# A change to a kernel

A Trainium2 kernel in Tile for eight cores. Each change is traced through the code before it is run; then its result is given, and at the end why.

## The inputs

From the reference program:

~~~python
D_MODEL = 1024
BATCH = 1
SEQ = 1024
DEPTH = 1
HEAD_DIM = 64
FOX_HEADS = 8
DIL_GROUPS = ((128, 1), (512, 4), (2048, 16))
DIL_HEADS_PER_GROUP = 4
DIL_HEADS = DIL_HEADS_PER_GROUP * len(DIL_GROUPS)
D_FF = 4 * D_MODEL
ROPE_THETA = 500000.0
ROPE_DIM = HEAD_DIM // 4
Q_BLOCK = 128
EPS = 1e-6
NEG_INF = -1e30
FOX_W = FOX_HEADS * HEAD_DIM
DIL_W = DIL_HEADS * HEAD_DIM
DIL_OUT_W = DIL_HEADS_PER_GROUP * HEAD_DIM
IN_SPLIT_SIZES = (FOX_W, FOX_W, FOX_W, FOX_HEADS, DIL_W, DIL_W, DIL_W, D_MODEL, D_MODEL)
D_IN = sum(IN_SPLIT_SIZES)
kernel_name = 'hybrid_fox_dilated_gated_block'
_drawn_inputs = setup_float32
def setup_float32(seed: int = 0) -> dict:
    key = jax.random.key(0)
    ks = jax.random.split(key, 12)
    f32 = jnp.float32
    def nrm(k, shape, fan_in):
        return jax.random.normal(k, shape, f32) * (fan_in ** -0.5)
    return {
        'x': jax.random.normal(ks[0], (BATCH, SEQ, D_MODEL), f32),
        'norm_attn_g': 1.0 + 0.02 * jax.random.normal(ks[1], (DEPTH, D_MODEL), f32),
        'w_in': nrm(ks[2], (DEPTH, D_MODEL, D_IN), D_MODEL),
        'b_forget': 2.0 + 0.5 * jax.random.normal(ks[3], (DEPTH, FOX_HEADS), f32),
        'w_branch_a': nrm(ks[4], (DEPTH, FOX_W, D_MODEL), FOX_W),
        'w_branch_b': nrm(ks[5], (DEPTH, DIL_OUT_W, D_MODEL), DIL_OUT_W),
        'w_out': nrm(ks[6], (DEPTH, D_MODEL, D_MODEL), D_MODEL),
        'norm_mlp_g': 1.0 + 0.02 * jax.random.normal(ks[7], (DEPTH, D_MODEL), f32),
        'w_up': nrm(ks[8], (DEPTH, D_MODEL, D_FF), D_MODEL),
        'w_down': nrm(ks[9], (DEPTH, D_FF, D_MODEL), D_FF),
        'norm_final_g': 1.0 + 0.02 * jax.random.normal(ks[10], (D_MODEL,), f32),
    }
def setup_float32(seed=0):
    import zlib
    import numpy as np
    out = dict(_drawn_inputs(seed))
    spreads = {}
    factors = {'norm_attn_g': 6.822, 'norm_mlp_g': 8.932, 'norm_final_g': 8.483}
    for name, (base, spread) in spreads.items():
        noise = np.random.default_rng([zlib.crc32(name.encode()), seed]).standard_normal(out[name].shape)
        drawn = base * np.exp(spread * noise) if base else spread * noise
        out[name] = __import__('jax').numpy.asarray(drawn.astype(out[name].dtype))
    for name, factor in factors.items():
        out[name] = (out[name] * factor).astype(out[name].dtype)
    return out
def setup_inputs():
    return {k: jnp.asarray(v).astype(jnp.bfloat16) for k, v in setup_float32(0).items()}
~~~

## The kernel

This version passes the check below.

~~~python
import numpy as np
import concourse.bass as bass
from concourse import mybir
F32 = mybir.dt.float32
BF16 = mybir.dt.bfloat16
F16 = mybir.dt.float16
ACT = mybir.ActivationFunctionType
ALU = mybir.AluOpType
AX = mybir.AxisListType
NEG = -1.0e30
EPS = 1e-6
NW = 15
GROUPS = [list(range(8))]
def input_shard_spec():
    return {"x": (None, ("core_a", "core_b", "hbm"), None)}
def _np_bf16():
    import ml_dtypes
    return ml_dtypes.bfloat16
def _tables():
    i = np.arange(128)
    tau = np.where(i < 64, 2 * i, 2 * (i - 64) + 1)
    m = np.arange(128)
    out = {}
    out["ident"] = np.eye(128)
    ok = tau[None, :] <= tau[:, None]
    out["fS"] = np.where(ok, 0, NEG)
    out["fT"] = np.where(ok.T, 0, NEG)
    d = m[:, None] - m[None, :]
    g2 = [np.where((d % 8 == 0) & (d + 128 * j >= 0), 0, NEG) for j in (3, 2, 1, 0)]
    g1 = [np.where((d % 2 == 0) & (d + 128 * j >= 0) & (d + 128 * j <= 256), 0, NEG) for j in (0, 1, 2)]
    MS, MT = [], []
    for p in range(2):
        g0 = {}
        for e in (-1, 0, 1):
            diff = (2 * m + p)[:, None] - (128 * e + tau)[None, :]
            g0[e] = np.where((diff >= 0) & (diff <= 128), 0, NEG)
        blocks = g2 + [g0[0], g0[1], g1[0], g1[1], g0[-1], g1[2]]
        MS.append(np.concatenate(blocks, 1))
        MT.append(np.concatenate([b.T for b in blocks], 1))
    out["MS"] = np.stack(MS)
    out["MT"] = np.stack(MT)
    inv = np.power(np.float32(500000.0), -np.arange(8, dtype=np.float32) * 2.0 / 16)
    def cs(t):
        a = (t.astype(np.float32)[..., None] * inv).astype(np.float32)
        c, s_ = np.cos(a), np.sin(a)
        return np.concatenate([c, c, s_, s_], -1).astype(np.float32)
    ropeA = cs(128 * np.arange(8)[None, :] + tau[:, None]).reshape(128, 256)
    ropeB = np.stack([cs(2 * (128 * np.arange(4)[None, :] + m[:, None]) + p).reshape(128, 128) for p in range(2)])
    tri = (tau[:, None] <= tau[None, :]).astype(np.float32)
    return out, np.concatenate([tri, np.ones((128, 128), np.float32), ropeA], 1), ropeB
def kernel(tc, ins, outs):
    nc = tc.nc
    x = ins["x"]
    w_in = ins["w_in"][0].rearrange("(k p) c -> p k c", p=128)
    wa_d = ins["w_branch_a"][0].rearrange("(k p) c -> p k c", p=128)
    wb_d = ins["w_branch_b"][0].rearrange("(k p) c -> p k c", p=128)
    wo_d = ins["w_out"][0].rearrange("(k p) c -> p k c", p=128)
    wu_d = ins["w_up"][0].rearrange("(k p) c -> p k c", p=128)
    wd_d = ins["w_down"][0].rearrange("(k p) c -> p k c", p=128)
    out = outs[0]
    bf = _np_bf16()
    tabs, tri_np, ropeB_np = _tables()
    inl = {k: nc.inline_tensor(np.ascontiguousarray(v.astype(bf)), name="tb_" + k) for k, v in tabs.items()}
    inl_tri = nc.inline_tensor(np.ascontiguousarray(tri_np.astype(np.float32)), name="tb_tri")
    inl_rb = nc.inline_tensor(np.ascontiguousarray(ropeB_np), name="tb_ropeb")
    from contextlib import ExitStack
    st = ExitStack()
    with st:
        cst = st.enter_context(tc.sbuf_pool(name="cst", bufs=1))
        wk = st.enter_context(tc.sbuf_pool(name="wk", bufs=1))
        w8 = st.enter_context(tc.sbuf_pool(name="w8", bufs=NW))
        ps = st.enter_context(tc.psum_pool(name="ps", bufs=2))
        BUFS = {"s": 3, "t": 2, "v": 1, "m": 1, "g": 1}
        def P(tag, name, shape=(128, 512), dt=F32):
            return ps.tile(list(shape), dt, name=name, tag=tag, bufs=BUFS[tag])
        def slot(name, shape, dt=BF16):
            return w8.tile(list(shape), dt, name=name, tag="w")
        ld = nc.sync.dma_start
        st.enter_context(tc.manual_schedule())
        chain = []
        def after(ins, name):
            tc.add_manual_dep(ins.ins, name, mybir.DependencyInfo(mybir.DependencyClass.Sync, mybir.DependencyReason.DATA),
                              reason="pace")
        def bulk(out_, in_, gate=None):
            n = out_.shape[1] // 2
            for h in range(2):
                d = ld(out=out_[:, h * n:(h + 1) * n, :], in_=in_[:, h * n:(h + 1) * n, :])
                if len(chain) >= 2:
                    after(d, chain[-2].ins.name)
                if gate is not None:
                    after(d, gate.ins.name)
                chain.append(d)
        nc.scalar.preload_act_table_set("natural_log_exp_and_others")
        wz = wk.tile([128, 512], BF16, name="wz")
        nc.vector.memset(wz[:], 0.0)
        def warm(n):
            for i in range(n):
                pz = P("t", "pz")
                nc.tensor.matmul(pz[:], wz[:, 0:128], wz[:], start=True, stop=True)
        warm(10)
        xo = cst.tile([128, 1024], BF16, name="xo")
        xv = x[0].rearrange("(i w) d -> w i d", w=2)
        ld(out=xo[0:64, :], in_=xv[0])
        nc.scalar.dma_start(out=xo[64:128, :], in_=xv[1])
        ident = cst.tile([128, 128], BF16, name="ident")
        ld(out=ident[:], in_=inl["ident"][:, :])
        g1v = cst.tile([128, 8], BF16, name="g1v")
        nc.gpsimd.dma_start(out=g1v[:], in_=ins["norm_attn_g"][0].rearrange("(k p) -> p k", p=128))
        pid = nc.sync.partition_id()
        par = pid % 2
        hj = pid // 2
        f64 = pid * 64
        j64 = hj * 64
        QB, KB, VB = 1544, 2312, 3080
        GA = 3848
        WA = slot("WA", [128, 8, 336])
        WB = slot("WB", [128, 8, 448])
        def lw(t, c, off, n=64):
            ld(out=t[:, :, c:c + n], in_=w_in[:, :, bass.ds(off, n)], allow_slow_non_contiguous=True)
        lw(WA, 0, j64 + VB)
        lw(WA, 64, f64 + 1024)
        lw(WA, 128, j64 + KB)
        lw(WA, 192, pid + 1536, 1)
        bfor = cst.tile([128, 1], BF16, name="bfor")
        ld(out=bfor[:], in_=ins["b_forget"][0:1, bass.ds(pid, 1)].to_broadcast([128, 1]))
        hTa = slot("hTa", [128, 4096], F16)
        hTb = slot("hTb", [128, 4096], F16)
        hown = slot("hown", [128, 8, 512], F16)
        HC = [t[:, i * 2048:(i + 1) * 2048].rearrange("p (r f) -> p r f", r=8) for t in (hTa, hTb) for i in range(2)]
        def hk(k, r0, r1):
            return HC[k // 2][:, r0:r1, (k % 2) * 128:(k % 2 + 1) * 128]
        idh = cst.tile([128, 128], F16, name="idh")
        nhalf = cst.tile([128, 1], F32, name="nhalf")
        epsv = cst.tile([128, 1], F32, name="epsv")
        nc.vector.memset(nhalf[:], -0.5)
        nc.vector.memset(epsv[:], EPS)
        QK = cst.tile([128, 5632], F16, name="QK")
        qf, kf, k0 = QK[:, 0:1024], QK[:, 1024:2048], QK[:, 2048:3072]
        k1, k2 = QK[:, 3072:3584], QK[:, 3584:4096]
        qD = QK[:, 4096:5632].rearrange("p (g c) -> p g c", g=3)
        aA = cst.tile([128, 8, 216], F16, name="aA")
        aB = cst.tile([128, 4, 450], F16, name="aB")
        F4 = cst.tile([128, 8, 4], F16, name="F4")
        xrA = wk.tile([128, 8, 65], F32, name="xrA")
        xrB = wk.tile([128, 4, 5, 16], F32, name="xrB")
        zf = wk.tile([128, 8], F32, name="zf")
        one8 = wk.tile([128, 8], F32, name="one8")
        G = nc.gpsimd
        def memsets():
            G.memset(aA[:].rearrange("p r (a c) -> p r a c", a=3)[:, :, 0:2, 64:65], 1.0)
            G.memset(aB[:, :, 384:385], 1.0)
            G.memset(aB[:, :, 449:450], 1.0)
            G.memset(F4[:, :, 0:1], 64.0)
            G.memset(one8[:], 1.0)
        wd = []
        def load_wd(i, gate=None):
            n_, c = i // 4, i % 4
            t = slot("wd%d" % i, [128, 8, 512])
            bulk(t[:], wd_d[:, c * 8:(c + 1) * 8, n_ * 512:(n_ + 1) * 512], gate)
            wd.append(t)
        sq = wk.tile([128, 2], F32, name="sq")
        rs1 = wk.tile([128, 1], F32, name="rs1")
        junk = wk.tile([128, 1024], BF16, name="junk", tag="junk", bufs=2)
        jk0 = wk.tile([128, 1024], BF16, name="jk0", tag="junk", bufs=2)
        nc.scalar.activation(junk[:, 0:512], xo[:, 0:512], ACT.Square, accum_out=sq[:, 0:1])
        nc.vector.tensor_tensor_reduce(jk0[:, 0:512], xo[:, 512:1024], xo[:, 512:1024], 1.0, 0.0, ALU.mult, ALU.add, accum_out=sq[:, 1:2])
        nc.vector.tensor_scalar(sq[:, 1:2], sq[:, 1:2], 1.0 / 1024, EPS, ALU.mult, ALU.add)
        nc.scalar.activation(rs1[:], sq[:, 0:1], ACT.Ln, bias=sq[:, 1:2], scale=1.0 / 1024)
        nc.scalar.activation(rs1[:], rs1[:], ACT.Exp, scale=-0.5)
        g1f = cst.tile([128, 8], F32, name="g1f")
        nc.vector.tensor_copy(g1f[:], g1v[:])
        dg = wk.tile([128, 128], F16, name="dg")
        nc.vector.tensor_scalar(dg[:], ident[:], rs1[:], None, ALU.mult)
        hs_ = wk.tile([128, 8, 128], F16, name="hsend")
        px = [P("s", "px", (128, 4, 128)) for _ in range(2)]
        for k in (0, 1, 4, 5, 2, 3, 6, 7):
            nc.tensor.matmul(px[k // 4][:, k % 4, :], xo[:, k * 128:(k + 1) * 128], dg[:], start=True, stop=True)
        warm(6)
        for c in (0, 1):
            sent = nc.vector.tensor_tensor(hs_[:, 2 * c:2 * c + 2, :], px[0][:, 2 * c:2 * c + 2, :],
                                    g1f[:, 2 * c:2 * c + 2].unsqueeze(2).to_broadcast([128, 2, 128]), ALU.mult)
        for k in range(4, 8):
            nc.scalar.activation(hs_[:, k, :], px[1][:, k % 4, :], ACT.Copy, scale=g1f[:, k:k + 1])
        nc.vector.tensor_copy(idh[:], ident[:])
        nc.vector.memset(QK[64:128, :], 0.0)
        nc.vector.memset(QK[64:68, 0:1024], 64.0)
        nc.vector.memset(QK[64:65, 0:1024], 0.0)
        nc.vector.memset(QK[64:65, 2048:4096], 64.0)
        for c_, o_ in ((208, f64), (272, f64 + 512)):
            d = ld(out=WA[:, :, c_:c_ + 64], in_=w_in[:, :, bass.ds(o_, 64)], allow_slow_non_contiguous=True)
            after(d, sent.ins.name)
        wgb = slot("wgb", [128, 4096])
        wg = wgb[:, 0:2048].rearrange("p (k c) -> p k c", c=256)
        wb = wgb[:, 2048:4096].rearrange("p (k c) -> p k c", c=1024)
        def load_wg(gate):
            for i in range(2):
                d = ld(out=wg[:, :, i * 128:(i + 1) * 128], in_=w_in[:, :, bass.ds(pid * 128 + (GA + i * 1024), 128)])
                after(d, gate.ins.name)
        pAs = [P(t, "pA", (128, 2, 193)) for t in ("s", "t", "v", "m")]
        pqs = [P(t, "pq", (128, 4, 128)) for t in ("t", "g")]
        def evacA(j, part):
            cp = nc.scalar.copy if j % 2 == 0 else nc.vector.tensor_copy
            R = slice(2 * j, 2 * j + 2)
            if part == 0:
                cp(xrA[:, R, :], pAs[j][:, :, 128:193])
            else:
                cp(aA[:, R, :].rearrange("p r (a c) -> p r a c", a=3)[:, :, :, 0:64], pAs[j][:, :, 0:192].rearrange("p r (a c) -> p r a c", a=3))
        def chunkA(c):
            first = None
            for R in range(8):
                for k in (2 * c, 2 * c + 1):
                    i_ = nc.tensor.matmul(pAs[R // 2][:, R % 2, :], hk(k, R, R + 1)[:, 0, :], WA[:, k, 0:193],
                                          start=(k == 0 and R % 2 == 0), stop=(k == 7 and R % 2 == 1))
                    first = first or i_
                if c == 3 and R % 2 == 1:
                    evacA(R // 2, 0)
                    if R < 7:
                        evacA(R // 2, 1)
            return first
        def chunkQ(c):
            for h in range(2):
                for k in (2 * c, 2 * c + 1):
                    nc.tensor.matmul(pqs[h][:], WA[:, k, 208:336], hk(k, 4 * h, 4 * h + 4), start=(k == 0), stop=(k == 7))
        def evacQK(h):
            q_ = pqs[h][:].rearrange("p r t -> p (r t)")
            nc.scalar.mul(qf[0:64, h * 512:(h + 1) * 512], q_[0:64, :], 0.125)
            nc.vector.tensor_copy(kf[0:64, h * 512:(h + 1) * 512], q_[64:128, :])
        pv = nc.gpsimd.partition_id() % 2
        with tc.collective(replica_groups=GROUPS, shared_outs=[hTa[:], hTb[:]], sems=4) as cc:
            sems = cc.sems
            for c in range(4):
                cc.remote_dma_broadcast_einops(HC[c], hs_[:, 2 * c:2 * c + 2, :].rearrange("p k t -> p (k t)"), remote_sem=sems[c],
                                               repeat="R p f -> S p R f")
            memsets()
            for c in range(4):
                cc.wait_inc(sems[c], 16, acquire=[HC[c]])
                G.tensor_copy(hown[:, 2 * c:2 * c + 2, :].rearrange("p k (r i) -> p r k i", i=64),
                              HC[c].rearrange("p r (k t) -> p r k t", k=2)[:, :, :, bass.ds(pv * 64, 64)])
                f_ = chunkA(c)
                if c == 0:
                    load_wg(f_)
                if c >= 1:
                    chunkQ(c - 1)
            chunkQ(3)
        for i, o_ in enumerate((QB, QB + 256, QB + 512, KB + 256, KB + 512, VB + 256, VB + 512)):
            ld(out=WB[:, :, i * 64:(i + 1) * 64], in_=w_in[:, :, bass.ds(j64 + o_, 64)], allow_slow_non_contiguous=True)
        rB = cst.tile([128, 4, 32], F32, name="rB")
        ld(out=rB[:].rearrange("p a b -> p (a b)"), in_=inl_rb[bass.ds(par, 1), :, :].rearrange("o p c -> (o p) c"))
        tri = cst.tile([128, 512], F32, name="tri")
        ld(out=tri[:], in_=inl_tri[:, :])
        def rope(xr, cos, sin, o1, o2, shp, nm, lo, hi):
            A_ = wk.tile(shp, F32, name="rpA" + nm)
            B_ = wk.tile(shp, F32, name="rpB" + nm)
            G.tensor_tensor(A_[:], xr, cos, ALU.mult)
            G.tensor_tensor(B_[:], xr, sin, ALU.mult)
            G.tensor_tensor(o1, lo(A_), hi(B_), ALU.subtract)
            G.tensor_tensor(o2, hi(A_), lo(B_), ALU.add)
        def projB(b):
            pB = [None]
            def part(k0_, k1_):
                if k0_ == 0:
                    pB[0] = P("s", "pB")
                for k in range(k0_, k1_):
                    nc.tensor.matmul(pB[0][:, 0:448], hown[:, k, b * 128:(b + 1) * 128], WB[:, k, :], start=(k == 0), stop=(k == 7))
                if k1_ == 8:
                    nc.scalar.copy(aB[:, b, 0:384], pB[0][:, 0:384])
                    nc.scalar.copy(aB[:, b, 385:449], pB[0][:, 384:448])
                    nc.scalar.copy(xrB[:, b], pB[0][:, 0:320].rearrange("p (h d) -> p h d", d=64)[:, :, 0:16])
                    qk = aB[:, b, 0:320].rearrange("p (h d) -> p h d", d=64)
                    rope(xrB[:, b], rB[:, b, 0:16].unsqueeze(1).to_broadcast([128, 5, 16]),
                         rB[:, b, 16:32].unsqueeze(1).to_broadcast([128, 5, 16]),
                         qk[:, :, 0:8], qk[:, :, 8:16], [128, 5, 16], "b", lambda t: t[:, :, 0:8], lambda t: t[:, :, 8:16])
            return [lambda: part(0, 4), lambda: part(4, 8)]
        fillB = [projB(b) for b in range(4)]
        fS = cst.tile([128, 128], BF16, name="fS")
        fT = cst.tile([128, 128], BF16, name="fT")
        ld(out=fS[:], in_=inl["fS"][:, :])
        ld(out=fT[:], in_=inl["fT"][:, :])
        MS = cst.tile([128, 1280], BF16, name="MS")
        MT = cst.tile([128, 1280], BF16, name="MT")
        ld(out=MS[:], in_=inl["MS"][bass.ds(par, 1), :, :].rearrange("o p c -> (o p) c"))
        ld(out=MT[:], in_=inl["MT"][bass.ds(par, 1), :, :].rearrange("o p c -> (o p) c"))
        wa = slot("wa", [128, 4, 1024])
        bulk(wa[:], wa_d)
        bulk(wb, wb_d)
        wo = []
        for n_ in range(2):
            t = slot("wo%d" % n_, [128, 8, 512])
            bulk(t[:], wo_d[:, :, n_ * 512:(n_ + 1) * 512])
            wo.append(t)
        g2v = cst.tile([128, 8], BF16, name="g2v")
        ld(out=g2v[:], in_=ins["norm_mlp_g"][0].rearrange("(k p) -> p k", p=128))
        gfv = cst.tile([128, 1024], BF16, name="gfv")
        ld(out=gfv[:], in_=ins["norm_final_g"][:].unsqueeze(0).to_broadcast([128, 1024]))
        wu = []
        def load_wu(c, gate=None):
            t = slot("wu%d" % c, [128, 8, 512])
            bulk(t[:], wu_d[:, :, c * 512:(c + 1) * 512], gate)
            wu.append(t)
        for c in range(4):
            load_wu(c)
        load_wu(4)
        load_wu(5)
        az = wk.tile([128, 8], F32, name="az")
        nc.vector.tensor_scalar(zf[:].unsqueeze(2), xrA[:, :, 64:65], bfor[:], None, ALU.add)
        nc.vector.tensor_scalar(az[:], zf[:], -1.0, None, ALU.mult)
        nc.vector.tensor_tensor(az[:], az[:], zf[:], ALU.min)
        nc.scalar.activation(az[:], az[:], ACT.Exp)
        nc.scalar.activation(az[:], az[:], ACT.Ln, bias=1.0)
        lf = wk.tile([128, 8], F32, name="lf")
        nc.vector.scalar_tensor_tensor(lf[:], zf[:], 0.0, az[:], ALU.min, ALU.subtract)
        cs = wk.tile([128, 8], F32, name="cs")
        nc.vector.tensor_tensor_scan(cs[:], one8[:], lf[:], 0.0, ALU.mult, ALU.add)
        nc.vector.tensor_tensor(cs[:], cs[:], lf[:], ALU.subtract)
        evacA(3, 1)
        for h in range(2):
            evacQK(h)
        nc.scalar.preload_act_table_set("exp_and_others")
        rA = tri[:, 256:512].rearrange("p (r c) -> p r c", c=32)
        rope(xrA[:, :, 0:16], rA[:, :, 0:16], rA[:, :, 16:32], aA[:, :, 144:152], aA[:, :, 152:160], [128, 8, 16], "a",
             lambda t: t[:, :, 0:8], lambda t: t[:, :, 8:16])
        pF = P("m", "pF")
        nc.tensor.matmul(pF[:, 0:8], tri[:, 0:128], lf[:], start=True, stop=False)
        nc.tensor.matmul(pF[:, 0:8], tri[:, 128:256], cs[:], start=False, stop=True)
        nF = wk.tile([128, 8], F32, name="nF")
        nc.vector.tensor_scalar(nF[:], pF[:, 0:8], -1.0 / 64, None, ALU.mult)
        for i in range(3):
            nc.vector.tensor_copy(F4[:, :, 1 + i], nF[:])
            if i < 2:
                nc.vector.tensor_tensor(nF[:], nF[:], F4[:, :, 1 + i], ALU.subtract)
        gS = cst.tile([128, 8, 256], F16, name="gS")
        def gates(a, h):
            pg = [None]
            def part(k0_, k1_):
                if k0_ == 0:
                    pg[0] = P("s" if a == 0 else "g", "pg")
                for k in range(k0_, k1_):
                    nc.tensor.matmul(pg[0][:].rearrange("p (s t) -> p s t", s=4), wg[:, k, a * 128:(a + 1) * 128], hk(k, 4 * h, 4 * h + 4), start=(k == 0), stop=(k == 7))
                if k1_ == 8:
                    nc.scalar.activation(gS[:, h * 4:h * 4 + 4, a * 128:(a + 1) * 128], pg[0][:].rearrange("p (s t) -> p s t", s=4), ACT.Tanh, scale=0.5)
            return [lambda: part(0, 4), lambda: part(4, 8)]
        fill = []
        for a in range(2):
            for h in range(2):
                fill += gates(a, h)
            if a == 0:
                for f in fillB:
                    fill += f
        def run_fill(n):
            for _ in range(min(n, len(fill))):
                fill.pop(0)()
        run_fill(2)
        for h in range(2):
            pr = P("t", "pr")
            for b in range(4):
                nc.tensor.matmul(pr[64:68, b * 128:(b + 1) * 128], F4[:, h * 4 + b, :], idh[:], start=True, stop=True)
            (nc.scalar.copy if h else nc.vector.tensor_copy)(kf[64:68, h * 512:(h + 1) * 512], pr[64:68, :])
        run_fill(1)
        def trK0():
            pt0 = P("v", "pt0", (128, 1024), F16)
            for R in range(8):
                nc.tensor.transpose(pt0[0:64, R * 128:(R + 1) * 128], aA[:, R, 144:208], idh[:])
            nc.scalar.copy(k0[0:64, :], pt0[0:64, :])
        def trB1():
            pt1 = P("v", "pt1", (128, 1024), F16)
            pt3 = P("m", "pt3", (128, 1024), F16)
            for b in range(4):
                nc.tensor.transpose(pt1[:, b * 128:(b + 1) * 128], aB[:, b, 0:128], idh[:])
                nc.tensor.transpose(pt3[:, b * 128:(b + 1) * 128], aB[:, b, 128:256], idh[:])
            nc.scalar.mul(qD[0:64, 0, :], pt1[0:64, 0:512], 0.125)
            nc.scalar.mul(qD[0:64, 1, :], pt1[64:128, 0:512], 0.125)
            nc.vector.tensor_scalar(qD[0:64, 2, :], pt3[0:64, 0:512], 0.125, None, ALU.mult)
            nc.vector.tensor_copy(k1[0:64, :], pt3[64:128, 0:512])
        def trB2():
            pt2 = P("v", "pt2", (128, 1024), F16)
            for b in range(4):
                nc.tensor.transpose(pt2[0:64, b * 128:(b + 1) * 128], aB[:, b, 256:320], idh[:])
            nc.vector.tensor_copy(k2[0:64, :], pt2[0:64, 0:512])
        po_cur = {}
        oF = cst.tile([64, 1024], BF16, name="oF")
        oD = cst.tile([64, 512], BF16, name="oD")
        def put_mrow(mx, q_ap, ncol):
            negm = wk.tile([128, 1], F16, name="negm", tag="negm", bufs=4)
            if ncol == 1:
                nc.vector.tensor_scalar(negm[:], mx[:, 0:1], -1.0 / 64, None, ALU.mult)
            elif ncol == 2:
                nc.vector.tensor_scalar(negm[:], mx[:, 0:1], mx[:, 1:2], -1.0 / 64, ALU.max, ALU.mult)
            else:
                nc.vector.tensor_scalar(mx[:, 0:1], mx[:, 0:1], mx[:, 1:2], None, ALU.max)
                nc.vector.tensor_scalar(negm[:], mx[:, 0:1], mx[:, 2:3], -1.0 / 64, ALU.max, ALU.mult)
            return negm
        class Fox:
            def __init__(self, b):
                self.b = b
            def s(self):
                b = self.b
                n = 128 * (b + 1)
                mx = wk.tile([128, 4], F32, name="mx", tag="mx", bufs=4)
                nb_ = 0
                for c0 in range(0, n, 512):
                    w_ = min(512, n - c0)
                    t = P("s", "sf")
                    last = c0 + w_ == n
                    nc.tensor.matmul(t[:, 0:w_], qf[:, b * 128:(b + 1) * 128], kf[:, c0:c0 + w_], start=True, stop=not last)
                    if last:
                        nc.tensor.matmul(t[:, w_ - 128:w_], ident[:], fS[:], start=False, stop=True)
                    nc.vector.reduce_max(mx[:, nb_:nb_ + 1], t[:, 0:w_], axis=AX.X)
                    nb_ += 1
                self.negm = put_mrow(mx, None, nb_)
            def m(self):
                pm = P("m", "pm")
                nc.tensor.matmul(pm[64:65, 0:128], self.negm[:], idh[:], start=True, stop=True)
                nc.scalar.copy(qf[64:65, self.b * 128:(self.b + 1) * 128], pm[64:65, 0:128])
            def t(self):
                b = self.b
                self.p = []
                for c0 in range(0, b + 1, 4):
                    e = min(c0 + 4, b + 1)
                    t = P("t", "sTf")
                    for kt in range(c0, e):
                        o_ = t[:, (kt - c0) * 128:(kt - c0 + 1) * 128]
                        nc.tensor.matmul(o_, kf[:, kt * 128:(kt + 1) * 128], qf[:, b * 128:(b + 1) * 128], start=True, stop=kt != b)
                        if kt == b:
                            nc.tensor.matmul(o_, ident[:], fT[:], start=False, stop=True)
                    pT = wk.tile([128, 512], BF16, name="pT", tag="pT", bufs=8)
                    nc.scalar.activation(pT[:, 0:(e - c0) * 128], t[:, 0:(e - c0) * 128], ACT.Exp)
                    self.p.append(pT)
            def v(self):
                b = self.b
                po = P("v", "poF", (128, 65))
                for kt in range(b + 1):
                    nc.tensor.matmul(po[:], self.p[kt // 4][:, (kt % 4) * 128:(kt % 4 + 1) * 128], aA[:, kt, 72:137],
                                     start=(kt == 0), stop=(kt == b))
                fin_o(po, otF, b)
        otF = wk.tile([128, 8, 64], BF16, name="otF")
        otD = wk.tile([128, 4, 64], BF16, name="otD")
        def fin_o(po, ot, b):
            rc = wk.tile([128, 1], F32, name="rc1", tag="rc1", bufs=4)
            nc.vector.reciprocal(rc[:], po[:, 64:65])
            nc.vector.tensor_scalar(ot[:, b, :], po[:, 0:64], rc[:], None, ALU.mult)
        def flip_o(ot, dst, b0, b1):
            pt = P("s", "pto", (128, 1024), BF16)
            for b in range(b0, b1):
                nc.tensor.transpose(pt[0:64, (b - b0) * 128:(b - b0 + 1) * 128], ot[:, b, :], ident[:])
            nc.vector.tensor_copy(dst[:, b0 * 128:b1 * 128], pt[0:64, 0:(b1 - b0) * 128])
        class Dil:
            def __init__(self, b):
                self.b = b
                g2 = [(k2, (b - j) * 128, 2, aB[:, b - j, 385:450]) for j in range(b, -1, -1)]
                g0 = {e: (k0, (2 * b + e) * 128, 0, aA[:, 2 * b + e, 0:65]) for e in (-1, 0, 1) if 2 * b + e >= 0}
                g1 = {j: (k1, (b - j) * 128, 1, aB[:, b - j, 320:385]) for j in range(min(b, 2) + 1)}
                it = g2 + [g0[0], g0[1], g1[0]]
                if b >= 1:
                    it += [g1[1], g0[-1]]
                if b >= 2:
                    it += [g1[2]]
                self.it = it
                self.m0 = (3 - b) * 128
            def chunks(self):
                for c0 in range(0, len(self.it), 4):
                    yield c0, self.it[c0:c0 + 4]
            def s(self):
                b = self.b
                mx = wk.tile([128, 4], F32, name="mx", tag="mx", bufs=4)
                nb_ = 0
                for c0, its in self.chunks():
                    t = P("s", "sd")
                    w_ = 128 * len(its)
                    for i, (kk, ko, g, vv) in enumerate(its):
                        nc.tensor.matmul(t[:, i * 128:(i + 1) * 128], qD[:, g, b * 128:(b + 1) * 128], kk[:, ko:ko + 128], start=True, stop=True)
                    jk = wk.tile([128, 512], BF16, name="jk", tag="junk", bufs=2)
                    nc.vector.tensor_tensor_reduce(jk[:, 0:w_], t[:, 0:w_], MS[:, self.m0 + c0 * 128:self.m0 + c0 * 128 + w_], 1.0, -3.0e38,
                                                   ALU.add, ALU.max, accum_out=mx[:, nb_:nb_ + 1])
                    nb_ += 1
                self.negm = put_mrow(mx, None, nb_)
            def m(self):
                pm = P("m", "pmD")
                nc.tensor.matmul(pm[64:65, 0:128], self.negm[:], idh[:], start=True, stop=True)
                nc.scalar.copy(qD[64:65, :, self.b * 128:(self.b + 1) * 128], pm[64:65, 0:128].unsqueeze(1).to_broadcast([1, 3, 128]))
            def t(self):
                b = self.b
                self.p = []
                for c0, its in self.chunks():
                    t = P("t", "sTd")
                    w_ = 128 * len(its)
                    for i, (kk, ko, g, vv) in enumerate(its):
                        mo = self.m0 + (c0 + i) * 128
                        nc.tensor.matmul(t[:, i * 128:(i + 1) * 128], kk[:, ko:ko + 128], qD[:, g, b * 128:(b + 1) * 128],
                                         start=True, stop=False)
                        nc.tensor.matmul(t[:, i * 128:(i + 1) * 128], ident[:], MT[:, mo:mo + 128], start=False, stop=True)
                    pT = wk.tile([128, 512], BF16, name="pT", tag="pT", bufs=8)
                    nc.scalar.activation(pT[:, 0:w_], t[:, 0:w_], ACT.Exp)
                    self.p.append(pT)
            def v(self):
                b = self.b
                po = P("v", "poD", (128, 65))
                n = len(self.it)
                for i, (kk, ko, g, vv) in enumerate(self.it):
                    nc.tensor.matmul(po[:], self.p[i // 4][:, (i % 4) * 128:(i % 4 + 1) * 128], vv, start=(i == 0), stop=(i == n - 1))
                fin_o(po, otD, b)
        def a2a(dst, src):
            with tc.collective(replica_groups=GROUPS, shared_outs=[dst], sems=1) as cc:
                (recv,) = cc.sems
                cc.remote_dma_broadcast_einops(dst, src, remote_sem=recv, rearrange="R p S f -> S p R f")
                cc.wait_inc(recv, 16, acquire=[dst])
        gR = cst.tile([128, 8, 256], F16, name="gR")
        rF = cst.tile([64, 8, 128], BF16, name="rF")
        rD = cst.tile([64, 8, 64], BF16, name="rD")
        pkF = wk.tile([128, 4, 128], BF16, name="pkF")
        def pack_f():
            rFv = rF[:].rearrange("p (i a) f -> p i a f", a=2)
            nc.vector.tensor_copy(pkF[64:128], rFv[:, :, 1])
            nc.vector.tensor_copy(pkF[0:64], rFv[:, :, 0])
        items = [Fox(b) for b in range(8)] + [Dil(b) for b in (3, 2, 1, 0)]
        N_ = len(items)
        ys = []
        def ya_part(h):
            t = P("s", "ya", (128, 4, 128))
            for r in range(4):
                c = (h * 4 + r) * 128
                for k in range(4):
                    nc.tensor.matmul(t[:, r, :], wa[:, k, c:c + 128], pkF[:, k, :], start=(k == 0), stop=(k == 3))
            ys.append(t)
        id2 = cst.tile([128, 128], BF16, name="id2")
        G.tensor_scalar(id2[:], ident[:], 2.0, None, ALU.mult)
        pos = []
        def seeds():
            for h in range(2):
                t = P("t", "pw", (128, 4, 128))
                for r in range(4):
                    c = (h * 4 + r) * 128
                    nc.tensor.matmul(t[:, r, :], xo[:, c:c + 128], id2[:], start=(r == 0), stop=False)
                pos.append(t)
        pre = {5: trK0, 7: lambda: (trB1(), trB2()), 8: lambda: flip_o(otF, oF, 0, 4), 10: lambda: flip_o(otF, oF, 4, 8),
               13: lambda: flip_o(otD, oD, 1, 4)}
        for i in range(N_ + 2):
            if 1 <= i < N_ + 1:
                items[i - 1].m()
            if i < N_:
                items[i].s()
            if i in pre:
                pre[i]()
            run_fill(2 if i < 3 else 1)
            if i == 11:
                pack_f()
            if i == 12:
                ya_part(0)
            if 2 <= i:
                items[i - 2].v()
            if 1 <= i < N_ + 1:
                items[i - 1].t()
            if i == 10:
                a2a(rF[:], oF[:].rearrange("p (s f) -> p s f", s=8))
            if i == 11:
                run_fill(99)
                a2a(gR[:], gS[:])
        flip_o(otD, oD, 0, 1)
        a2a(rD[:], oD[:].rearrange("p (s f) -> p s f", s=8))
        ya_part(1)
        seeds()
        m1 = wk.tile([128, 8, 128], BF16, name="m1", tag="xt", bufs=3)
        m2 = wk.tile([128, 8, 128], BF16, name="m2", tag="xt", bufs=3)
        mixT = wk.tile([128, 8, 128], BF16, name="mixT", tag="xt", bufs=3)
        pkD = wk.tile([128, 2, 128], BF16, name="pkD")
        rDv = rD[:].rearrange("p (i a w) f -> p i a w f", a=2, w=2)
        pkDv = pkD[:].rearrange("p i (w f) -> p i w f", w=2)
        def gate(dst, h, a, t):
            hs = slice(h * 4, h * 4 + 4)
            nc.vector.scalar_tensor_tensor(dst[:, hs], gR[:, hs, a * 128:(a + 1) * 128], 1.0, t[:], ALU.add, ALU.mult)
        gate(m1, 0, 0, ys[0])
        for i in range(2):
            nc.scalar.copy(pkDv[0:64, i], rDv[:, i, 0])
            got = nc.vector.tensor_copy(pkDv[64:128, i], rDv[:, i, 1])
        gate(m1, 1, 0, ys[1])
        load_wu(6, got)
        load_wu(7, got)
        for i in range(3):
            load_wd(i)
        for h in range(2):
            t = P("s", "yb", (128, 4, 128))
            for r in range(4):
                c = (h * 4 + r) * 128
                for k in range(2):
                    nc.tensor.matmul(t[:, r, :], wb[:, k, c:c + 128], pkD[:, k, :], start=(k == 0), stop=(k == 1))
            hs = slice(h * 4, h * 4 + 4)
            gate(m2, h, 1, t)
            nc.vector.tensor_tensor(mixT[:, hs], m1[:, hs], m2[:, hs], ALU.add)
        load_wd(3)
        for kh in range(2):
            for r in range(8):
                t = pos[r // 4]
                for k in range(kh * 4, kh * 4 + 4):
                    nc.tensor.matmul(t[:, r % 4, :], wo[r // 4][:, k, (r % 4) * 128:(r % 4 + 1) * 128], mixT[:, k, :], start=False, stop=(k == 7 and r % 4 == 3))
        x1g = wk.tile([128, 8, 128], BF16, name="x1g", tag="xt", bufs=3)
        x1h = wk.tile([128, 8, 128], F16, name="x1h", tag="xt", bufs=3)
        g2h = cst.tile([128, 8], F32, name="g2h")
        nc.vector.tensor_scalar(g2h[:], g2v[:], 0.5, None, ALU.mult)
        for h in range(2):
            hs = slice(h * 4, h * 4 + 4)
            nc.vector.tensor_tensor(x1g[:, hs], pos[h][:], g2h[:, hs].unsqueeze(2).to_broadcast([128, 4, 128]), ALU.mult)
            nc.scalar.mul(x1h[:, hs], pos[h][:], 0.5)
        for i in range(4, 7):
            load_wd(i)
        uT = slot("uT", [128, 32, 128])
        x1t = wk.tile([128, 1024], F32, name="x1t", tag="f4", bufs=2)
        ss2 = wk.tile([128, 1], F32, name="ss2")
        r2 = wk.tile([128, 1], F32, name="r2")
        pus = {}
        def up(c, k0_, k1_):
            if k0_ == 0:
                pus[c] = P("s", "pu", (128, 4, 128))
            for f in range(4):
                for k in range(k0_, k1_):
                    nc.tensor.matmul(pus[c][:, f, :], wu[c][:, k, f * 128:(f + 1) * 128], x1g[:, k, :], start=(f == 0 and k == 0), stop=(f == 3 and k == 7))
        up(0, 0, 4)
        up(1, 0, 4)
        for c in range(8):
            up(c, 4 if c < 2 else 0, 8)
            pu = pus[c]
            ur = wk.tile([128, 4, 128], F32, name="ur", tag="rc", bufs=2)
            nc.scalar.activation(ur[:], pu[:], ACT.Relu)
            nc.vector.tensor_tensor(uT[:, c * 4:c * 4 + 4, :], ur[:], ur[:], ALU.mult)
            if c == 1:
                load_wd(7)
                pt = P("g", "ptx", (128, 1024), F16)
                for r in range(8):
                    nc.tensor.transpose(pt[:, r * 128:(r + 1) * 128], x1h[:, r, :], idh[:])
                nc.vector.tensor_copy(x1t[:], pt[:])
                junk = wk.tile([128, 1024], BF16, name="junk", tag="junk", bufs=2)
                nc.scalar.activation(junk[:], x1t[:], ACT.Square, accum_out=ss2[:])
                nc.vector.tensor_scalar(ss2[:], ss2[:], 1.0 / 1024, EPS, ALU.mult, ALU.add)
                nc.vector.reciprocal(r2[:], ss2[:])
        ally0 = slot("ally0", [128, 8, 512])
        ally1 = slot("ally1", [128, 8, 512])
        rall = cst.tile([128, 8, 1], F32, name="rall")
        ss3 = wk.tile([128, 3], F32, name="ss3")
        r3 = wk.tile([128, 1], F32, name="r3")
        sd = wk.tile([128, 1024], BF16, name="sd", tag="xt", bufs=3)
        x2 = wk.tile([128, 1024], F32, name="x2", tag="f4", bufs=2)
        pieces = [(0, 512), (512, 384), (896, 128)]
        a1 = ally1[:].rearrange("p r c -> p (r c)")
        dsts = [ally0[:], a1[:, 0:3072].rearrange("p (r c) -> p r c", r=8), a1[:, 3072:4096].rearrange("p (r c) -> p r c", r=8)]
        nc.scalar.preload_act_table_set("natural_log_exp_and_others")
        with tc.collective(replica_groups=GROUPS, shared_outs=[ally0[:], ally1[:], rall[:]], sems=4) as cc:
            sems = cc.sems
            for j, (c0, w_) in enumerate(pieces):
                pd = P("t", "pd")
                for f in range(32):
                    t = wd[(c0 // 512) * 4 + f // 8]
                    nc.tensor.matmul(pd[:, 0:w_], uT[:, f, :], t[:, f % 8, c0 % 512:c0 % 512 + w_], start=(f == 0), stop=(f == 31))
                nc.vector.scalar_tensor_tensor(x2[:, c0:c0 + w_], pd[:, 0:w_], r2[:], x1t[:, c0:c0 + w_], ALU.mult, ALU.add)
                junk = wk.tile([128, 1024], BF16, name="junk", tag="junk", bufs=2)
                nc.scalar.activation(junk[:, 0:w_], x2[:, c0:c0 + w_], ACT.Square, accum_out=ss3[:, j:j + 1])
                nc.vector.tensor_tensor(sd[:, c0:c0 + w_], x2[:, c0:c0 + w_], gfv[:, c0:c0 + w_], ALU.mult)
                if j == 1:
                    nc.vector.tensor_scalar(ss3[:, 0:1], ss3[:, 0:1], ss3[:, 1:2], 1.0 / 1024, ALU.add, ALU.mult)
                    nc.vector.tensor_scalar(ss3[:, 0:1], ss3[:, 0:1], EPS, None, ALU.add)
                if j == 2:
                    nc.scalar.activation(r3[:], ss3[:, 2:3], ACT.Ln, bias=ss3[:, 0:1], scale=1.0 / 1024)
                    nc.scalar.activation(r3[:], r3[:], ACT.Exp, scale=-0.5)
                cc.remote_dma_broadcast_einops(dsts[j], sd[:, c0:c0 + w_], remote_sem=sems[j], repeat="R p f -> S p R f")
            cc.remote_dma_broadcast_einops(rall[:], r3[:], remote_sem=sems[3], repeat="R p f -> S p R f")
            for j in range(3):
                cc.wait_inc(sems[j], 16, acquire=[dsts[j]])
            cc.wait_inc(sems[3], 16, acquire=[rall[:]])
        ov = out[0].rearrange("(s i w) d -> w i s d", i=64, w=2)
        ys = [slot("y0", [128, 4, 1024]), slot("y1", [128, 4, 1024])]
        done = 0
        for R in range(8):
            y = ys[R // 4][:, R % 4, :]
            rs = rall[:, R, :]
            nc.vector.tensor_scalar(y[:, 0:512], ally0[:, R, :], rs, None, ALU.mult)
            nc.scalar.activation(y[:, 512:896], dsts[1][:, R, :], ACT.Copy, scale=rs)
            nc.vector.tensor_scalar(y[:, 896:1024], dsts[2][:, R, :], rs, None, ALU.mult)
            if R in (0, 1, 3, 5, 7):
                for w in range(2):
                    (nc.gpsimd.dma_start if w else ld)(out=ov[w][:, done:R + 1, :], in_=ys[R // 4][w * 64:(w + 1) * 64, done % 4:R % 4 + 1, :])
                done = R + 1
~~~

## The check

Each version is built for the chip and then run in the instruction-level simulator with its race detector on. The run must end, and the outputs must be finite and agree with the reference within bounds. A version can fail by a data race, a semaphore race, a deadlock, NaN or inf, wrong values, a read of memory that it has not written, or a refusal by the build. The simulator fills memory that was never written with NaN and refuses most reads of bytes that still belong to an earlier tile. Tile gives a tile its slot at its first write; tiles of one tag take their slots in the order in which the code first writes them, while other ready work may be reordered; a deadlock over slots is found when the kernel is built. The race detector takes semaphore waits and drains, with what follows from them, as order. Queue order serves between TensorE's matmuls and transposes, except in the row-tile case below; on another engine it does not order a compute instruction's write after an earlier compute instruction's read, whatever the distance. It also counts as data races, when nothing orders them, two engines on one PSUM bank and 32-partition quadrant, reads included; two matmuls from different row tiles of one tiling mode into one bank and quadrant; and two Pool instructions in which different Q7 cores both read or both write the same 16 partitions, the cores being counted from each operand's start partition. A wait on an engine's compute instruction covers its earlier compute instructions. Most reads of SBUF or PSUM bytes last written under another tensor's name are refused, padding included.

## Change 1, to the kernel above

~~~diff
--- before.py
+++ after.py
@@ -175,7 +175,7 @@
         px = [P("s", "px", (128, 4, 128)) for _ in range(2)]
         for k in (0, 1, 4, 5, 2, 3, 6, 7):
             nc.tensor.matmul(px[k // 4][:, k % 4, :], xo[:, k * 128:(k + 1) * 128], dg[:], start=True, stop=True)
-        warm(6)
+        warm(14)
         for c in (0, 1):
             sent = nc.vector.tensor_tensor(hs_[:, 2 * c:2 * c + 2, :], px[0][:, 2 * c:2 * c + 2, :],
                                     g1f[:, 2 * c:2 * c + 2].unsqueeze(2).to_broadcast([128, 2, 128]), ALU.mult)
@@ -239,9 +239,8 @@
                 f_ = chunkA(c)
                 if c == 0:
                     load_wg(f_)
-                if c >= 1:
-                    chunkQ(c - 1)
-            chunkQ(3)
+            chunkQ(0)
+            chunkQ(1)
         for i, o_ in enumerate((QB, QB + 256, QB + 512, KB + 256, KB + 512, VB + 256, VB + 512)):
             ld(out=WB[:, :, i * 64:(i + 1) * 64], in_=w_in[:, :, bass.ds(j64 + o_, 64)], allow_slow_non_contiguous=True)
         rB = cst.tile([128, 4, 32], F32, name="rB")
@@ -312,14 +311,7 @@
         cs = wk.tile([128, 8], F32, name="cs")
         nc.vector.tensor_tensor_scan(cs[:], one8[:], lf[:], 0.0, ALU.mult, ALU.add)
         nc.vector.tensor_tensor(cs[:], cs[:], lf[:], ALU.subtract)
-        evacA(3, 1)
-        for h in range(2):
-            evacQK(h)
-        nc.scalar.preload_act_table_set("exp_and_others")
-        rA = tri[:, 256:512].rearrange("p (r c) -> p r c", c=32)
-        rope(xrA[:, :, 0:16], rA[:, :, 0:16], rA[:, :, 16:32], aA[:, :, 144:152], aA[:, :, 152:160], [128, 8, 16], "a",
-             lambda t: t[:, :, 0:8], lambda t: t[:, :, 8:16])
-        pF = P("m", "pF")
+        pF = P("s", "pF")
         nc.tensor.matmul(pF[:, 0:8], tri[:, 0:128], lf[:], start=True, stop=False)
         nc.tensor.matmul(pF[:, 0:8], tri[:, 128:256], cs[:], start=False, stop=True)
         nF = wk.tile([128, 8], F32, name="nF")
@@ -328,6 +320,15 @@
             nc.vector.tensor_copy(F4[:, :, 1 + i], nF[:])
             if i < 2:
                 nc.vector.tensor_tensor(nF[:], nF[:], F4[:, :, 1 + i], ALU.subtract)
+        chunkQ(2)
+        chunkQ(3)
+        evacA(3, 1)
+        for h in range(2):
+            evacQK(h)
+        nc.scalar.preload_act_table_set("exp_and_others")
+        rA = tri[:, 256:512].rearrange("p (r c) -> p r c", c=32)
+        rope(xrA[:, :, 0:16], rA[:, :, 0:16], rA[:, :, 16:32], aA[:, :, 144:152], aA[:, :, 152:160], [128, 8, 16], "a",
+             lambda t: t[:, :, 0:8], lambda t: t[:, :, 8:16])
         gS = cst.tile([128, 8, 256], F16, name="gS")
         def gates(a, h):
             pg = [None]
@@ -349,13 +350,12 @@
         def run_fill(n):
             for _ in range(min(n, len(fill))):
                 fill.pop(0)()
-        run_fill(2)
         for h in range(2):
             pr = P("t", "pr")
             for b in range(4):
                 nc.tensor.matmul(pr[64:68, b * 128:(b + 1) * 128], F4[:, h * 4 + b, :], idh[:], start=True, stop=True)
             (nc.scalar.copy if h else nc.vector.tensor_copy)(kf[64:68, h * 512:(h + 1) * 512], pr[64:68, :])
-        run_fill(1)
+        run_fill(2)
         def trK0():
             pt0 = P("v", "pt0", (128, 1024), F16)
             for R in range(8):
@@ -372,7 +372,7 @@
             nc.vector.tensor_scalar(qD[0:64, 2, :], pt3[0:64, 0:512], 0.125, None, ALU.mult)
             nc.vector.tensor_copy(k1[0:64, :], pt3[64:128, 0:512])
         def trB2():
-            pt2 = P("v", "pt2", (128, 1024), F16)
+            pt2 = P("s", "pt2", (128, 1024), F16)
             for b in range(4):
                 nc.tensor.transpose(pt2[0:64, b * 128:(b + 1) * 128], aB[:, b, 256:320], idh[:])
             nc.vector.tensor_copy(k2[0:64, :], pt2[0:64, 0:512])
@@ -531,7 +531,7 @@
                     c = (h * 4 + r) * 128
                     nc.tensor.matmul(t[:, r, :], xo[:, c:c + 128], id2[:], start=(r == 0), stop=False)
                 pos.append(t)
-        pre = {5: trK0, 7: lambda: (trB1(), trB2()), 8: lambda: flip_o(otF, oF, 0, 4), 10: lambda: flip_o(otF, oF, 4, 8),
+        pre = {5: trK0, 7: lambda: (trB1(), trB2()), 6: lambda: flip_o(otF, oF, 0, 4), 10: lambda: flip_o(otF, oF, 4, 8),
                13: lambda: flip_o(otD, oD, 1, 4)}
         for i in range(N_ + 2):
             if 1 <= i < N_ + 1:
@@ -540,7 +540,7 @@
                 items[i].s()
             if i in pre:
                 pre[i]()
-            run_fill(2 if i < 3 else 1)
+            run_fill(2 if i < 4 else 1)
             if i == 11:
                 pack_f()
             if i == 12:
@@ -557,7 +557,6 @@
         flip_o(otD, oD, 0, 1)
         a2a(rD[:], oD[:].rearrange("p (s f) -> p s f", s=8))
         ya_part(1)
-        seeds()
         m1 = wk.tile([128, 8, 128], BF16, name="m1", tag="xt", bufs=3)
         m2 = wk.tile([128, 8, 128], BF16, name="m2", tag="xt", bufs=3)
         mixT = wk.tile([128, 8, 128], BF16, name="mixT", tag="xt", bufs=3)
@@ -586,6 +585,7 @@
             gate(m2, h, 1, t)
             nc.vector.tensor_tensor(mixT[:, hs], m1[:, hs], m2[:, hs], ALU.add)
         load_wd(3)
+        seeds()
         for kh in range(2):
             for r in range(8):
                 t = pos[r // 4]
~~~

### Trace

1. The diff, hunk by hunk.
- `warm(6)` becomes `warm(14)`: eight more `pz` tiles, tag "t" (2 slots), TensorE only.
- `chunkQ(0)` and `chunkQ(1)` now run after the four `chunkA` calls, still inside the collective. They touch `pqs` (tags "t" and "g"), `WA` and `hTa`/`hTb`.
- `pF` moves from tag "m" to tag "s" and comes before `evacA(3, 1)`, `evacQK`, the exp table preload and `rope`.
- `chunkQ(2)`, `chunkQ(3)`, then those evacuations, the preload and the rope follow the `F4` loop, outside the collective.
- Fill: 2+1 initial parts become 2, placed after `pr`.
- `pt2` moves from tag "v" to tag "s".
- `flip_o(otF, oF, 0, 4)` moves from iteration 8 to 6.
- `run_fill(2 if i < 3 ...)` becomes `i < 4`.
- `seeds()` moves after the yb loop and `load_wd(3)`.

2. Warm-up. Each `pz` is written by one matmul and read by nobody, so a slot's next tile follows a TensorE write, and the queue orders those. The count before `pAs[1]` goes from 16 to 24. `px` sits in tag "s", so the evacuations into `hs_` share no bank with the added matmuls. `wz` is memset before the first call. Closed.

3. The `pqs` accumulation. Does splitting it around `pF` damage the sum? `start=(k == 0)` holds only in `chunkQ(0)` and `stop=(k == 7)` only in `chunkQ(3)`, and the calls still run 0, 1, 2, 3. Both banks stay held: `pqs[0]` in "t" beside `pAs[1]`, `pqs[1]` in "g". The Trainium skill's PSUM page limits a first matmul's clearing to its own 2 KiB bank and quadrants; `pF[:, 0:8]` with `start=True` lies in an "s" bank, so the partial sums in "t" and "g" keep their bits. Closed.

4. Reads of `hk` outside the `with`. `chunkQ(2)` and `chunkQ(3)` read k = 4..7 from `hTb`. `cc.wait_inc(sems[c], 16, acquire=[HC[c]])` was met for c = 2 and 3 inside the block, and `chunkA(2)` and `chunkA(3)`, earlier on the same TensorE queue, already consumed those bytes under that dependency. No later tile may take the slot before `gates` has read `hk`, for all k and both halves. Closed. `WA[:, k, 208:336]` is written by the two loads behind `sent`, long before.

5. Slots of tag "w". `WA` now lives until the later `chunkQ(3)`. First writes in code order: WA, the two hT, hown, wgb, WB, wa, wo0, wo1, wu0..wu5, which is 15 = `NW`. The first tile that needs a freed slot is `wu6`, after the item loop, when `WA` is long dead. Nothing before `chunkQ(3)` waits for that slot.

6. `pF` in tag "s". First writes there: `px[0]`, `px[1]`, `pAs[0]`, then `pF`. `px[0]` is freed by the two vector operations into `hs_`, `px[1]` by the scalar copies, and `pAs[0]` by `evacA(0, 0)` and `evacA(0, 1)` at R = 1 of `chunkA(3)`. Can the chain to `pF` form a cycle? `pF` needs `lf` and `cs`, these need `xrA[:, :, 64:65]`, and that needs `evacA(j, 0)` for all j, all emitted in `chunkA(3)`. None of it needs `chunkQ(2)` or the delayed `evacA(3, 1)`. TensorE waits at `pF` for Vector and Scalar, whose earlier work does not wait for later TensorE work. `tri` is loaded with no gate on any of it. No cycle.

7. Late evacuation. `evacA(3, 1)` reads `pAs[3]` (tag "m"). With `pF` gone from "m", the next "m" tile is `pm` in `items[0].m()`, at i = 1, after it. `rope` still follows `evacA(3, 1)`, so `aA[:, 6:8, 144:160]` gets the raw copy first and the rotated values second. `xrA` is complete. Closed by the line order.

8. Tables. Exp and Ln on `az` run before the moved preload, under the natural_log set. `evacQK` uses a scalar multiply, and copies exist in every set by the Trainium skill's ScalarE page. The first Tanh, in the first complete fill, comes after the preload now that `run_fill(2)` follows `pr`. Closed.

9. `pr` tiles. Two "t" tiles need `pAs[1]` and `pqs[0]` gone: the first is evacuated at R = 3 of `chunkA(3)`, the second by `evacQK(0)`, which reads all 128 partitions in two instructions. Both precede. `kf[64:68]` is disjoint from `evacQK`'s `kf[0:64]`. `F4` columns 1..3 are written before `pr`, column 0 in `memsets()`. `items[0].s()` comes later.

10. Fill count. The list holds 4 + 8 + 4 = 16 parts, those of `projB` at 4..11. New totals: 2 before the loop; i = 0: 4, 1: 6, 2: 8, 3: 10, 4: 11, 5: 12, 6: 13, 7: 14, 8: 15, 9: 16. The old totals were 3, 5, 7, 9, 10, 11, 12, and so on, equal from i = 3. `aB` is complete after i = 5, while `trB1` and `trB2` run at i = 7. `gS` is complete at i = 9, before `a2a(gR[:], gS[:])` at i = 11.
Does an open accumulation starve "s"? Only `projB(3)` is split, from i = 4 to i = 5. Between, `items[5].s()` (n = 768) takes two "sf" tiles, so three slots suffice, and each `sf` is freed by `reduce_max`. The split gates of a = 1 use "g", free since `evacQK(1)`.

11. `flip_o(otF, oF, 0, 4)` at i = 6. It reads `otF[:, 0..3]`. `items[i - 2].v()` at i = 5 is item 3, so blocks 0..3 are written. The `pre` call at i = 6 comes before item 4's `v()`, which is not needed. "s" at i = 6: two `sf`, then `pto`, freed by the copy. The second half runs at i = 10, after item 7's `v()` at i = 9, and the oF exchange follows it. No unwritten byte is read.

12. `pt2` in "s". 1024 F16 values are 2 KiB, one bank, as for `pto`. At i = 7 the order is sf, sf, pt2; every earlier holder is evacuated. Only `pt2[0:64, 0:512]` is written and read. With 128-wide step-1 outputs each pair of transposed 2-byte elements fills an aligned word, as the PSUM page asks. `k2[0:64, :]` is ready before Dil(3) reads it at i = 8. Tag "v" just loses one tile.

13. `seeds()` later. `pos` is only read by the wo loop, which follows. Tag "t" after the loop holds nothing else, as "yb" uses "s". `start=(r == 0)` still clears each bank once, later r overwrite, and the wo matmuls add with `start=False`. `xo` and `id2` are in the constant pool with one buffer and never rewritten. Closed.

14. Weighing. No access without a writer, no starved slot and no broken accumulation group was found. The riskiest change is the split `chunkQ` around the re-tagged `pF`; it closes on the order 0, 1, 2, 3 with separate banks and on `evacA(R // 2, 0)` inside `chunkA(3)`. The early flip closes on `items[i - 2].v()` at i = 5. The forecast is a pass.

Verdict before the run: it passes the check (chance of passing: 92 in 100).

### Result

The version passed the check.

## Why change 1 passed

A near version deadlocked:

~~~text
concourse.bass_interp.DeadlockException: Deadlock detected!
Tile pF_402 (needed by I-403, InstMatmult from kernel.py::315) is waiting for a slot of tag 'm' of pool 'ps' (bufs=1); all of that tag's slots are held by pA_233.
If the tiles on a line above must be live at the same time, raise bufs= for their tag or give some of them another tag.
Core 0, ins I-404, InstMatmult from kernel.py::316 deadlocked waiting for instruction I-403, InstMatmult from kernel.py::315 to start in instruction I-404
Core 0, ins I-406, InstTensorScalarPtr from kernel.py::318 deadlocked waiting for instruction I-404, InstMatmult from kernel.py::316 to complete in instruction I-406
[cut]
~~~

From that version to this one:

~~~diff
--- before.py
+++ after.py
@@ -312,5 +312,5 @@
         nc.vector.tensor_tensor_scan(cs[:], one8[:], lf[:], 0.0, ALU.mult, ALU.add)
         nc.vector.tensor_tensor(cs[:], cs[:], lf[:], ALU.subtract)
-        pF = P("m", "pF")
+        pF = P("s", "pF")
         nc.tensor.matmul(pF[:, 0:8], tri[:, 0:128], lf[:], start=True, stop=False)
         nc.tensor.matmul(pF[:, 0:8], tri[:, 128:256], cs[:], start=False, stop=True)
~~~

The easiest place to break was the `pF` tile, which the change puts ahead of `evacA(3, 1)`. The line that keeps it right is `pF = P("s", "pF")`.

Tag "m" has one slot (`"m": 1`), and `pAs[3]` holds it. `chunkA(3)` runs `evacA(3, 0)` at R = 7, but `if R < 7` leaves out part 1. So the tile stays live until `evacA(3, 1)`, now written after the `F4` loop.

With `P("m", "pF")`, the message says that `pF_402` waits for the slot held by `pA_233` and that I-404 waits for I-403. I-406, the `nF` operation, waits on Vector for I-404. For j = 3, `evacA` uses `nc.vector.tensor_copy`, so the release likely stands behind I-406 on Vector under `tc.manual_schedule()`. That closes the cycle, found while building, so nothing reaches a chip.

In tag "s" there are three slots. `px[0]`, `px[1]` and `pAs[0]` came first; `pF` can take that of `px[0]`, read out by the two `hs_` operations long before. The chain to `lf` and `cs` needs only part 0 of the evacuations.

In the kernel before the change, `evacA(3, 1)` stood before `pF`, so tag "m" was safe there. The deciding rule, a slot freed only after the old tile's last access, here the read in `evacA(3, 1)`, comes from the message and the code.

The trace in hindsight. The forecast was right. Steps 6 and 7 decided it: slot of `px[0]` for `pF`, and "m" left to `pAs[3]` until `evacA(3, 1)`; the near version's message confirms the second.

Step 4, "was met for c = 2 and 3 inside the block": `wait_inc` executes nothing; the reads of `HC[c]` wait, first in that core's later readers such as `chunkA`. The conclusion stands.

Step 13, "`pos` is only read by the wo loop": that loop accumulates into it; the `x1g` and `x1h` lines read it. Also "Tag "t" after the loop holds nothing else": three `pd` tiles take "t" later, after those reads.

Step 1, "`hTa`/`hTb`": `chunkQ(0)` and `chunkQ(1)` take k = 0..3 and so read `hTa` only; `hTb` is read by the two later calls. Step 8, "now that `run_fill(2)` follows `pr`", is not the reason: the preload is written ahead of every `run_fill` call in both versions. Neither slip changes a conclusion.

The other counts, 24 warm tiles, 15 slots, 16 fill parts, recount the same. The pass settles the doubts on fill order, the early flip and late `seeds()` for the simulator.

To carry over. When a PSUM tile is moved ahead of an evacuation, check that its tag has a slot whose last reader is written earlier. Where it has none, and the new tile needs the slot that the delayed evacuation frees, check that this evacuation does not queue behind a consumer of the new tile on the same engine.
